# A change to a kernel

A Trainium2 kernel in raw Bass. Each change is traced through the code before it is run; then its result is given, and at the end why.

## The inputs

From the reference program:

~~~python
D_MODEL = 1024
BATCH = 1
SEQ = 128
DEPTH = 2
DEC_BATCH = 1
DEC_SEQ = 256
PAST_LEN = 128
GRID_W = 64
EPS = 1e-6
SSD_HEADS = 16
SSD_HEAD_DIM = 64
D_INNER = SSD_HEADS * SSD_HEAD_DIM
SSD_GROUPS = 2
HEADS_PER_GROUP = SSD_HEADS // SSD_GROUPS
SSD_STATE = 128
SSD_CONV = 3
SSD_CHUNK = 128
CONV_CH = D_INNER + 2 * SSD_GROUPS * SSD_STATE
MLA_HEADS = 16
Q_LORA = 384
KV_LORA = 256
QK_NOPE = 64
ROPE_DIM = 32
V_DIM = 64
ROPE_THETA = 10000.0
Q_BLOCK = 128
ATTN_SCALE = (QK_NOPE + ROPE_DIM) ** -0.5
FFT_GROUPS = 4
FFT_GROUP_W = 256
FFT_W = FFT_GROUPS * FFT_GROUP_W
D_FF = 2816
FFN_CONV = 3
N_BRANCH = 3
OFF_XBC = D_INNER
OFF_DT = OFF_XBC + CONV_CH
OFF_QD = OFF_DT + 2 * SSD_HEADS
OFF_KVD = OFF_QD + Q_LORA
OFF_FFT = OFF_KVD + KV_LORA + ROPE_DIM
IN_COLS = OFF_FFT + FFT_W
kernel_name = "hybrid_ssd_mla_fnet_diffusion_step"
~~~

The reference program's inputs, by name, type and shape:

~~~text
x_prompt: float32 [1, 128, 1024]
x_sample: float32 [1, 256, 1024]
cache_ckv: float32 [1, 2, 128, 256]
cache_kpe: float32 [1, 2, 128, 32]
state_ssm: float32 [1, 2, 2, 16, 64, 128]
c: float32 [1, 1024]
c_ctx: float32 [1024]
w_ada: float32 [2, 1024, 6144]
b_ada: float32 [2, 6144]
g_pre_mix: float32 [2, 1024]
g_post_mix: float32 [2, 1024]
g_pre_ffn: float32 [2, 1024]
g_post_ffn: float32 [2, 1024]
w_in: float32 [2, 1024, 4288]
w_gate: float32 [2, 1024, 3072]
b_gate: float32 [2, 3072]
w_o: float32 [2, 1024, 1024]
conv_ssd_w: float32 [2, 3, 1536]
conv_ssd_b: float32 [2, 1536]
dt_bias: float32 [2, 2, 16]
a_log: float32 [2, 2, 16]
d_skip: float32 [2, 16]
g_ssd_norm: float32 [2, 1024]
w_ssd_out: float32 [2, 1024, 1024]
g_q_norm: float32 [2, 384]
w_q_up: float32 [2, 384, 1536]
g_kv_norm: float32 [2, 256]
w_kv_up: float32 [2, 256, 2048]
w_mla_out: float32 [2, 1024, 1024]
w_fft_out: float32 [2, 1024, 1024]
w_up: float32 [2, 1024, 5632]
conv_ffn_w: float32 [2, 3, 5632]
conv_ffn_b: float32 [2, 5632]
w_down: float32 [2, 2816, 1024]
~~~

## The kernel

This version passes the check below. Parts that the changes do not touch are left out, as marked.

~~~python
from contextlib import ExitStack
import numpy as np
import concourse.bass as bass
from concourse import mybir
F32 = mybir.dt.float32
F32R = mybir.dt.float32r
BF16 = mybir.dt.bfloat16
ALU = mybir.AluOpType
ACT = mybir.ActivationFunctionType
AX = mybir.AxisListType
P = 128
LAYERS = 2
CTX, LAT, PAST = 128, 256, 128
T = CTX + LAT
KEYS = T + PAST
D = 1024
DB = D // P
# ... lines 18 to 23 left out
QB, KVB = QL // P, KVL // P
XBC_B = 12
FF_B = 22
# ... lines 27 to 32 left out
CHUNKS = T // P
PROB = 3 * LAT + CTX
RING = 4
AHEAD = 2
STAGES = {}
TILES = 0
# ... lines 39 to 43 left out
TURNS = TILES // RING
# ... lines 45 to 51 stand in the diff
                      ("b_gate", 24), ("conv_w", 36), ("conv_b", 12), ("ffn_w", 132), ("ffn_b", 44),
# ... lines 53 to 63 left out
class Signal:
    def __init__(self, sem, per_layer):
        self.sem, self.per_layer = sem, per_layer
# ... lines 67 to 73 stand in the diff
    ctx = ExitStack()
    with ctx:
        def sb(name, shape, dt=F32):
            return ctx.enter_context(nc.sbuf_tensor(name, shape, dt))
        def sem(name):
            return ctx.enter_context(nc.semaphore(name))
        def signal(name, per_layer):
            return Signal(sem(name), per_layer)
# ... lines 82 to 90 left out
        coef = sb("coef", [P, 6, DB, 2])
# ... lines 92 to 97 left out
        wide = sb("wide", [P, DB, T])
        mix = sb("mix", [P, DB, T])
        root = sb("root", [P, T])
        rstd = sb("rstd", [P, T])
        conv = sb("conv", [P, AHEAD, T])
        gate = sb("gate", [P, T])
        gated = sb("gated", [P, T])
        kpe = sb("kpe", [96, KEYS])
        low = mix[:, 0:KVB + QB, :]
        ckv = sb("ckv", [P, KVB, KEYS])
        stat = sb("stat", [P, 8])
        region = sb("region", [P, 12 * 1024])
        def view(at, shape):
            n = int(np.prod(shape))
            v = region[:, at:at + n]
            names = [chr(97 + i) for i in range(len(shape))]
            if len(shape) == 1:
                return v
# ... lines 116 to 123 stand in the diff
        b_tok = view(4608, [CHUNKS, 256])
        cb = view(5376, [CHUNKS * 2, P])
        kpe_raw = region[:, 6144:6144 + CTX]
        xdt = view(6912, [2, D])
        decay = view(8960, [2 * HALF, P])
        h_state = view(8960, [2, D])
# ... lines 130 to 139 left out
        rot = conv
        f_ch = view(0, [CHUNKS, GROUPS, 512])
        dft = view(12288 - N_DFT, [N_DFT])
        dts = sb("dts", [P, 9, CHUNKS * 32])
        dta_parts = sb("dta_parts", [P, 3, CHUNKS * 32], BF16)
        tri_bf = sb("tri_bf", [P, 2, P], BF16)
# ... lines 146 to 155 stand in the diff
        def param(name, i=0, n=1):
# ... lines 157 to 159 left out
        ones = const("ones")
# ... lines 161 to 165 left out
        pick = const("pick")
# ... lines 167 to 172 left out
        arrived = [Signal(sem(f"arrived{j}"), 16 * TURNS) for j in range(RING)]
        hi_made = signal("hi_made", TILES)
        lo_made = signal("lo_made", TILES)
        used = signal("used", TILES)
        taken = signal("taken", TILES)
        ready = sem("ready")
        cond_ready = sem("cond_ready")
# ... lines 180 to 195 stand in the diff
        kvq_value = signal("kvq_value", 5)
# ... lines 197 to 204 left out
        silu_done = signal("silu_done", XBC_B + FF_B + DB)
        ag_value = signal("ag_value", FF_B)
        misc_copied = signal("misc_copied", 1)
        cache_in = signal("cache_in", 32)
        params_in = signal("params_in", 16)
        caches_free = signal("caches_free", 1)
# ... lines 211 to 251 left out
        f_ready = signal("f_ready", DB)
# ... lines 253 to 257 left out
        down_taken = signal("down_taken", DB // 2 + DB)
# ... lines 259 to 287 left out
        def squares_at(L, n, i):
            return squares.at(L, sum(NORM_BLOCKS[:n - 1]) + i)
        def settle(eng, mark):
            eng.sem_inc(mark, 1)
        def after(dve):
            settle(dve, dve_marks)
            return dve.engine_nop()
# ... lines 295 to 311 left out
        def ssd(pe, L):
# ... lines 313 to 356 left out
            def rows(u):
                c, g, d = UNITS[u]
                if u >= 2:
                    pe.wait_ge(decay_ready.sem, decay_ready.at(L, u - 1))
                for h in range(HALF):
                    bank = ps[:, 4 + 2 * (u % 2) + h // 4, :]
                    if h % 4 == 0:
                        pe.matmul(bank, ident_bf[:, :], repeat(far_bf[:, d, :], 4), start=True, stop=False)
                    at = c * 32 + d * 16 + g * HALF + h
                    for i in range(3):
                        m = pe.matmul(bank[:, h % 4 * P:(h % 4 + 1) * P],
                                      dta_parts[:, i, at:at + 1].broadcast_to([P, P]), tri_bf[:, d, :],
                                      start=False, stop=(h % 4 == 3 and i == 2))
                m.then_inc(rows_made.sem, 1)
# ... lines 371 to 540 left out
        def gates(L, act, refill, stage, branch):
            def body(t, turn, j, k, i, is_gate):
                refill(L, t, turn, j)
                if is_gate:
                    act.wait_ge(taken.sem, taken.at(L, t + AHEAD))
                    act.activation(gate[:, :], ps[:, 2 * (j % 2), 0:T], ACT.Sigmoid,
                                   bias=param_at("b_gate", i + branch * DB, 1, 0)).then_inc(gate_made.sem, 1)
# ... lines 548 to 563 left out
        def ssd_act(L, act):
# ... lines 565 to 585 left out
            for u, (c, g, d) in enumerate(UNITS):
# ... lines 587 to 591 left out
                for h in range(HALF):
                    at = c * 32 + d * 16 + g * HALF + h
                    m = act.activation(decay[:, u % 2 * HALF + h, :],
                                       ps[:, 4 + 2 * (u % 2) + h // 4, h % 4 * P:(h % 4 + 1) * P], ACT.Exp,
                                       bias=dts[:, 3, at:at + 1])
# ... lines 597 to 639 left out
        def o_hi(L, b):
            nc.scalar.wait_ge(o_ready.sem, o_ready.at(L, 2 * b + 2))
            nc.scalar.activation(y_hi[:, b, :], wide[:, b, :], ACT.Copy).then_inc(y_hi_made.sem, 1)
        def y_los(L, n, value):
            dve = nc.vector
            for k in range(DB):
                dve.wait_ge(y_hi_made.sem, y_hi_made.at(L, n * DB + k + 1))
                dve.tensor_tensor(y_lo[:, k, :], value(k), y_hi[:, k, :].bitcast(F32), ALU.subtract)\
# ... lines 648 to 658 stand in the diff
                dve.wait_ge(used.sem, used.at(L, t + 1))
                bank = ps[:, 2 * (j % 2), 0:T]
                if branch == 0:
                    dve.tensor_tensor(mix[:, i, :], gate[:, :], bank, ALU.mult).then_inc(taken.sem, 1)
                else:
                    dve.wait_ge(mixed.sem, mixed.at(L, i + (1 + (branch - 1) * DB)))
# ... lines 665 to 670 stand in the diff
        def per_chunk(ap):
            return ap.rearrange("p (c n) -> p c n", c=CHUNKS)
        def dt_magnitude(L, dve, link):
            dt, mag = dts[:, 0, :], dts[:, 2, :]
            dve.wait_ge(dt_in.sem, dt_in.at(L, 1))
            link(L, dve.tensor_tensor(per_chunk(dt), per_chunk(dt), repeat(param("dt_bias", 0, 32), CHUNKS), ALU.add))
# ... lines 677 to 867 left out
        def _(pool):
            pool.dma_start(cond[:, :, :], a_cond).then_inc(loaded, 16)
# ... lines 870 to 876 stand in the diff
                elif g == 6:
                    pool.wait_ge(pos_made.sem, pos_made.at(L, DB))
# ... lines 879 to 900 stand in the diff
                pool.dma_start(o_kpe[L], kpe_raw[64:96, :]).then_inc(stored, 16)
                pool.wait_ge(ckv_ready.sem, ckv_ready.at(L, 1))
                settle(pool, pool_marks)
                pool.dma_start(o_ckv[L], ckv[:, :, 0:CTX]).then_inc(stored, 16)
# ... lines 905 to 911 left out
                pool.wait_ge(cache_in.sem, cache_in.at(L, 32))
# ... lines 913 to 920 left out
                pool.tensor_copy(k_t[64:96, :, :], repeat(kpe[64:96, :], HALF)).then_inc(kpe_spread.sem, 1)
                for i in range(HALF):
                    pool.wait_ge(q_rot.sem, q_rot.at(L, 3 * i + 2))
                    settle(pool, pool_marks)
                    q_pe = q_t[64:96, 2 * (i % 4):2 * (i % 4) + 2, :]
                    pool.tensor_tensor(q_pe, q_pe, rot[64:96, :, :], ALU.add).then_inc(q_rot.sem, 1)
                pool.wait_ge(o_made.sem, o_made.at(L, HEADS))
                settle(pool, pool_marks)
# ... lines 929 to 934 stand in the diff
            pool.wait_ge(state_out.sem, LAYERS * 32)
            for j in range(AHEAD):
                pool.wait_ge(arrived[j].sem, 16 * (LAYERS * TURNS + 1))
        @block.tensor
        def _(pe):
# ... lines 940 to 952 left out
            def tile_product(t, j, hi, lo, parts=None, banks=2):
# ... lines 954 to 958 left out
                m.then_inc(used.sem, 1)
            def project(L, stage, hi, lo, parts=None, banks=2):
                def body(t, turn, j, k):
                    tile_in(L, t, 2 if isinstance(k, int) else banks)
                    tile_product(t, j, hi, lo, parts if isinstance(k, int) and k == 0 else None, banks)
                if parts and STAGES[stage][0] % RING == 0:
                    lagged(pe, *STAGES[stage], body)
                else:
                    through(pe, stage, body)
# ... lines 968 to 977 stand in the diff
                        m.then_inc(sums.sem, 1)
            def out_project(L, stage, branch):
                def body(t, turn, j, k):
                    tile_in(L, t)
                    first = isinstance(k, int) and k == 1
                    tile_product(t, j, *((h_hi, h_lo) if j % 2 == 0 else (y_hi, y_lo)),
                                 (y_lo_made, y_lo_made.at(L, branch * DB + 1)) if first else None)
# ... lines 985 to 1008 stand in the diff
            pe.wait_ge(side_used.sem, 2)
# ... lines 1010 to 1022 stand in the diff
                side(L, 4)
                norm_sum(L, 3, mix[:, KVB + QB:, :])
# ... lines 1025 to 1027 left out
                columns(L, 4)
# ... lines 1029 to 1031 left out
                columns(L, 5)
                pe.wait_ge(cols_taken.sem, cols_taken.at(L, 3))
# ... lines 1034 to 1036 left out
                project(L, "f", h_hi, h_lo)
# ... lines 1038 to 1053 stand in the diff
                        pe.wait_ge(down_taken_act.sem, down_taken_act.at(L, 2))
                    project(L, f"up{half}", h_hi, h_lo, None if half else (h_lo_made, h_lo_made.at(L, DB + 1)),
                            banks=4)
                    if half:
                        pe.wait_ge(down_taken.sem, down_taken.at(L, DB // 2))
# ... lines 1059 to 1065 left out
                    for k in range(FF_H):
# ... lines 1067 to 1069 left out
                        for n, b in enumerate(DOWN_LAST[half] if k else fresh + [own] + ups):
                            if k == 0 and b == own:
                                pe.wait_ge(rows_out.sem, rows_out.at(L, 11 + half))
# ... lines 1073 to 1078 left out
                                m.then_inc(down_made.sem, 1)
# ... lines 1080 to 1087 stand in the diff
                act.wait_ge(used.sem, used.at(L, t + 1))
                nxt = (j + AHEAD) % RING
                act.wait_ge(arrived[nxt].sem, arrived[nxt].at(L, 16 * (turn + (j + AHEAD) // RING + 1)))
# ... lines 1091 to 1099 stand in the diff
                act.wait_ge(sums.sem, sums.at(L, n))
                act.activation(root[:, :], ps[:, 7, 0:T], ACT.Sqrt, scale=1.0 / width, bias=eps[:, 0:1])\
                   .then_inc(roots.sem, 1)
# ... lines 1103 to 1115 stand in the diff
                    if k:
                        hi(k - 1)
                hi(DB - 1)
            eps = stat[:, 7:8]
            act.wait_ge(loaded, 48)
            act.wait_ge(ready, 1)
            act.activation(cond_pad[:, :, 0:2], cond[:, :, :], ACT.Silu).then_inc(cond_ready, 1)
            for t in range(AHEAD):
# ... lines 1124 to 1137 stand in the diff
                    act.activation(conv[:, j % 2, :], ps[:, tile_bank(j, 4), 0:T], ACT.Identity,
                                   scale=param_at(w_name, k, 3, 1), bias=param_at(b_name, k, 1, 0))\
                       .then_inc(conv_mid.sem, 1)
                def xbc_silu(j, k):
                    act.wait_ge(conv_done.sem, conv_done.at(L, k + 1))
                    act.activation(xbc[:, k, :], conv[:, j % 2, :], ACT.Silu).then_inc(silu_done.sem, 1)
                def proj(t, turn, j, k):
                    refill(L, t, turn, j)
                    if not (isinstance(k, int) and k < 2):
                        act.wait_ge(silu_done.sem, silu_done.at(L, k - 1))
# ... lines 1148 to 1164 left out
                act.activation(dts[:, 0, :], ps[:, 6, 0:96], ACT.Copy).then_inc(dt_in.sem, 1)
# ... lines 1166 to 1168 left out
                act.activation(dts[:, 4, 0:32], param("a_log", 0, 32), ACT.Exp).then_inc(dt_exp.sem, 1)
                act.wait_ge(kvq_value.sem, kvq_value.at(L, 2))
                act.wait_ge(cache_in.sem, cache_in.at(L, 32))
                for k in range(KVB):
                    act.activation(ckv_hi[:, k, :], ckv[:, k, :], ACT.Copy).then_inc(kvq_hi_made.sem, 1)
                for k in range(QB):
                    square(mix[:, KVB + QB + k, :], low[:, KVB + k, :])
                rows(L, 4)
# ... lines 1177 to 1184 stand in the diff
                    act.wait_ge(y_value.sem, y_value.at(L, k + 1))
                    square(mix[:, k, :], wide[:, k, :])
                through(act, "z", z_tile)
                z_square(DB - 1)
                norm(L, 4, D)
                for k in range(DB):
                    act.wait_ge(y_value.sem, y_value.at(L, DB + k + 1))
                    act.activation(y_hi[:, k, :], wide[:, k, :], ACT.Copy).then_inc(y_hi_made.sem, 1)
                rows(L, 5)
                gates(L, act, refill, "out_ssd", 0)
                L = anew(act, L)
                attention_act(L, act, refill, 0)
# ... lines 1197 to 1204 stand in the diff
                    act.activation(f_ch[:, i // GROUPS, i % GROUPS, :], ps[:, 4 + i % 4, :], ACT.Copy)\
                       .then_inc(ch_taken.sem, 1)
                for b in range(DB):
                    act.wait_ge(pos_made.sem, pos_made.at(L, b + 1))
                    act.activation(y_hi[:, b, :], ps[:, 4 + b % 4, 0:T], ACT.Copy).then_inc(y_hi_made.sem, 1)
                gates(L, act, refill, "out_fft", 2)
                for k in range(DB):
                    act.wait_ge(mixed.sem, mixed.at(L, 1 + DB + k + 1))
                    if k == 0:
# ... lines 1214 to 1235 stand in the diff
                    def finish(j, k, a, i, half=half, base=base):
                        if a:
                            act.wait_ge(conv_done.sem, conv_done.at(L, k + (XBC_B + base + 1)))
                            act.activation(gate[:, :], conv[:, j % 2, :], ACT.Silu).then_inc(silu_done.sem, 1)
                        else:
                            act.wait_ge(ag_value.sem, ag_value.at(L, i + (half * FF_H + 1)))
                            act.activation(y_hi[:, i, :], gated[:, :], ACT.Copy).then_inc(y_hi_made.sem, 1)
                    def up(t, turn, j, k, a, i, half=half, base=base):
                        refill(L, t, turn, j)
                        first = isinstance(k, int)
                        if a and not (first and k < 2):
                            act.wait_ge(silu_done.sem, silu_done.at(L, i + (XBC_B + DB + half * FF_H)))
# ... lines 1248 to 1256 left out
                    for k in range(FF_H - 1):
                        refill(L, t0 + k, (t0 + k) // RING, (t0 + k) % RING)
                    if half == 0:
                        for n in range(1, DB, 2):
                            b = DOWN_LAST[0][n]
                            act.wait_ge(down_made.sem, down_made.at(L, n + 1))
                            act.activation(wide[:, b, :], ps[:, b, 0:T], ACT.Copy).then_inc(down_taken_act.sem, 1)
# ... lines 1264 to 1273 stand in the diff
            def link(L, ins):
# ... lines 1275 to 1277 left out
            def split(L, t, turn, j):
                dve.wait_ge(hi_made.sem, hi_made.at(L, t + AHEAD + 1))
                dve.tensor_tensor(w_lo[:, j % AHEAD, :], raw[:, (j + AHEAD) % RING, :],
                                  w_hi[:, j % AHEAD, :].bitcast(F32), ALU.subtract).then_inc(lo_made.sem, 1)
            def lo_part(out, value, hi):
                return dve.tensor_tensor(out, value, hi.bitcast(F32), ALU.subtract)
            def tick_taken():
                after(dve).then_inc(taken.sem, 1)
            def norm(L, n):
                dve.wait_ge(roots.sem, roots.at(L, n))
                link(L, dve.reciprocal(rstd[:, :], root[:, :]))
            def times_rstd(n, k, src):
                dve.tensor_tensor(wide[:, k, :], src[:, k, :], rstd[:, :], ALU.mult).then_inc(scaled_by.sem, 1)
            def modulate(L, which):
# ... lines 1292 to 1301 stand in the diff
                lo(DB - 1)
            def vector(L, v):
                which, kind = v // 3, v % 3
# ... lines 1305 to 1311 stand in the diff
                if kind == 1:
                    link(L, dve.scalar_tensor_tensor(
                        out=out, in0=mod[:, :, :], scalar=1.0,
                        in1=spread(param(("g_pre_mix", "g_pre_ffn")[which], 0, DB), 2), op0=ALU.add, op1=ALU.mult))
                elif kind == 2:
                    link(L, dve.tensor_tensor(out, mod[:, :, :],
                                              spread(param(("g_post_mix", "g_post_ffn")[which], 0, DB), 2), ALU.mult))
            def add_squares(L, which, k):
                dve.wait_ge(squares.sem, squares_at(L, 4 + which, k + 1))
                if k > 1:
                    dve.wait_ge(added.sem, added.at(L, which * (DB - 1) + k - 1))
                dve.tensor_tensor(mix[:, 0, :], mix[:, 0, :], mix[:, k, :], ALU.add).then_inc(added.sem, 1)
# ... lines 1324 to 1365 left out
                tick_taken()
# ... lines 1367 to 1380 stand in the diff
                    taps(L, k, j, "conv_w", k, None)
# ... lines 1382 to 1385 left out
                split(L, t, t // RING, j)
                dve.wait_ge(misc_copied.sem, misc_copied.at(L, 1))
                bank = ps[:, tile_bank(j, 4), :]
                dve.tensor_tensor(gated[64:96, :], bank[32:64, 0:T], rope[32:64, :], ALU.mult).then_inc(kpe_ready.sem, 1)
                dve.tensor_tensor(kpe[64:96, 0:T], bank[64:96, 0:T], rope[64:96, :], ALU.mult).then_inc(kpe_ready.sem, 1)
                dve.wait_ge(kpe_ready.sem, kpe_ready.at(L, 2))
                tick_taken()
                dve.tensor_tensor(kpe[64:96, 0:T], kpe[64:96, 0:T], gated[64:96, :], ALU.add).then_inc(kpe_ready.sem, 1)
# ... lines 1394 to 1405 left out
                for k in range(KVB):
                    after(dve).then_inc(kvq_value.sem, 1)
                for k in range(KVB):
                    dve.wait_ge(kvq_hi_made.sem, kvq_hi_made.at(L, k + 1))
                    lo_part(ckv_lo[:, k, :], ckv[:, k, :], ckv_hi[:, k, :]).then_inc(kvq_lo_made.sem, 1)
                step_sizes(L, dve, link)
                norm(L, 3)
                for k in range(QB):
                    dve.scalar_tensor_tensor(out=low[:, KVB + k, :], in0=low[:, KVB + k, :], scalar=param("g_q", k),
                                             in1=rstd[:, :], op0=ALU.mult, op1=ALU.mult).then_inc(kvq_value.sem, 1)
                cumulated(L, dve, link)
                for k in range(QB):
                    dve.wait_ge(kvq_hi_made.sem, kvq_hi_made.at(L, KVB + k + 1))
# ... lines 1419 to 1428 stand in the diff
                add_squares(L, 0, DB - 1)
                norm(L, 4)
                for k in range(DB):
                    dve.scalar_tensor_tensor(out=wide[:, k, :], in0=wide[:, k, :], scalar=param("g_ssd", k),
                                             in1=rstd[:, :], op0=ALU.mult, op1=ALU.mult).then_inc(y_value.sem, 1)
# ... lines 1434 to 1439 left out
                through(dve, "f", lambda t, turn, j, k: (split(L, t, turn, j),
                                                        dve.wait_ge(f_ready.sem, f_ready.at(L, k + 1)),
                                                        tick_taken()))
                y_los(L, 2, lambda k: ps[:, 4 + k % 4, 0:T])
# ... lines 1444 to 1464 stand in the diff
                        dve.wait_ge(y_hi_made.sem, y_hi_made.at(L, i + (4 * DB + half * FF_H + 1)))
                        lo_part(y_lo[:, i, :], gated[:, :], y_hi[:, i, :]).then_inc(y_lo_made.sem, 1)
                    def up(t, turn, j, k, a, i, half=half):
                        split(L, t, turn, j)
# ... lines 1469 to 1472 left out
                        else:
                            if not (isinstance(i, int) and i == 0):
                                dve.wait_ge(y_lo_made.sem, y_lo_made.at(L, i + (4 * DB + half * FF_H)))
                            dve.wait_ge(silu_done.sem, silu_done.at(L, i + (XBC_B + DB + half * FF_H + 1)))
# ... lines 1477 to 1485 left out
                    if half == 0:
                        for n in range(0, DB, 2):
                            b = DOWN_LAST[0][n]
                            dve.wait_ge(down_made.sem, down_made.at(L, n + 1))
                            dve.tensor_copy(wide[:, b, :], ps[:, b, 0:T]).then_inc(down_taken.sem, 1)
                    else:
                        dve.wait_ge(down_taken.sem, down_taken.at(L, DB // 2))
                        dve.wait_ge(down_taken_act.sem, down_taken_act.at(L, DB // 2))
                        for n, b in enumerate(DOWN_LAST[1]):
# ... lines 1495 to 1508 stand in the diff
    angle = 2 * np.pi * ((i[:, None] * i[None, :]) % n) / n
    return np.cos(angle) * scale, np.sin(angle) * scale
# ... lines 1511 to 1518 left out
        at, n = CONSTS[name]
# ... lines 1520 to 1555 left out
        def cols(matrix, at, n=P):
# ... lines 1557 to 1575 left out
        for half in range(2):
# ... lines 1577 to 1593 left out
def pack_params(w):
    out = np.zeros((LAYERS, P, N_PARAMS), np.float32)
    def put(name, value):
        at, n = PARAMS[name]
        out[:, :, at:at + n] = value.transpose(1, 0, 2)
    def columns(v):
        return v.reshape(LAYERS, -1, P).transpose(2, 0, 1)
# ... lines 1601 to 1649 left out
~~~

## The check

Each version is built for the chip and then run in the instruction-level simulator with its race detector on. The run must end, and the outputs must be finite and agree with the reference within bounds. A version can fail by a data race, a semaphore race, a deadlock, NaN or inf, wrong values, a read of memory that it has not written, or a refusal by the build. The simulator fills memory that was never written with NaN and refuses most reads of bytes that still belong to an earlier tile. The race detector takes semaphore waits and drains, with what follows from them, as order. Queue order serves between TensorE's matmuls and transposes, except in the row-tile case below; on another engine it does not order a compute instruction's write after an earlier compute instruction's read, whatever the distance. It also counts as data races, when nothing orders them, two engines on one PSUM bank and 32-partition quadrant, reads included; two matmuls from different row tiles of one tiling mode into one bank and quadrant; and two Pool instructions in which different Q7 cores both read or both write the same 16 partitions, the cores being counted from each operand's start partition. A wait on an engine's compute instruction covers its earlier compute instructions. Most reads of SBUF or PSUM bytes last written under another tensor's name are refused, padding included.

## Change 1, to the kernel above

~~~diff
--- before.py
+++ after.py
@@ -45,7 +45,9 @@
 assert TILES % RING == 0
 SIDE = 12
 SIDE_TILES = 4
-SIDE_ARRIVED = [16, 16, 32, 32, 64, 64, 80, 80, 96, 96, 112, 112]
+SIDE_SLOT = [0, 1, 2, 3, 0, 1, 0, 1, 0, 1, 0, 1]
+SIDE_QUEUE = [0, 1, 2, 3, 0, 1, 0, 1, 0, 1, 0, 1]
+SIDE_ARRIVED = [16, 16, 16, 32, 48, 48, 64, 64, 80, 80, 96, 96]
 PARAMS = {}
 N_PARAMS = 0
 for _name, _count in (("b_ada", 48), ("g_pre_mix", 8), ("g_post_mix", 8), ("g_pre_ffn", 8), ("g_post_ffn", 8),
@@ -67,7 +69,7 @@
     def at(self, layer, n):
         return layer * self.per_layer + n
 NORM_BLOCKS = (DB, KVB, QB, DB, DB, DB, DB)
-DOWN_LAST = ((3, 0, 1, 2, 4, 5, 7, 6), (7, 0, 1, 2, 3, 4, 5, 6))
+DOWN_LAST = ((3, 0, 1, 2, 4, 5, 7, 6), (7, 4, 0, 1, 2, 3, 5, 6))
 DVE_LINKS = 57
 def build_program(nc, a_x, a_cond, a_state, a_ckv, a_kpe, a_params, a_consts, a_weights, a_ada,
                   o_x, o_ckv, o_kpe, o_state):
@@ -116,8 +118,9 @@
             return v.rearrange(f"p ({' '.join(names)}) -> p {' '.join(names)}",
                                **dict(zip(names[1:], shape[1:])))
         tok_major = "p k n -> p (k n)"
-        side_slot = [view(0, [SIDE_TILES, 1024]), view(4096, [SIDE_TILES, 1024])]
-        mod_rows = region[:, 12032:12032 + 2 * P]
+        side_slot = [view(4096 * i, [SIDE_TILES, 1024]) for i in range(3)]
+        side_spare = [mix[:, :, :].rearrange(tok_major), ckv[:, :, :].rearrange(tok_major)]
+        last_squares = [conv[:, 0, :], conv[:, 1, :], gate[:, :], gated[:, :]]
         side_three = {4: wide[:, :, :].rearrange(tok_major), 5: view(0, [3 * 1024])}
         side_last = view(11008, [1024])
         xbc = view(0, [XBC_B, T])
@@ -146,10 +149,14 @@
         far_bf = sb("far_bf", [P, 2, P], BF16)
         ident_bf = sb("ident_bf", [P, P], BF16)
         dt_t = gated[0:32, :]
+        def mod_rows(g):
+            if g == 4:
+                return region[:, 12032:12032 + 2 * P]
+            return dts[:, :, :].rearrange("p a b -> p (a b)")[:, g % 2 * 2 * P:(g % 2 + 1) * 2 * P]
         ps = ctx.enter_context(nc.psum_tensor("ps", [P, 8, 512], F32))
         flat = ps[:, :, :].rearrange("p b n -> p (b n)")
         acum_ps = ps[:, 6, 96:96 + 192]
-        mod_cols = ps[:, 4, T:T + 16]
+        mod_cols = [ps[:, 4, T + 16 * i:T + 16 * (i + 1)] for i in range(2)]
         def const(name):
             at, n = CONSTS[name]
             return consts[:, at:at + n] if at < N_KEPT else dft[:, at - N_KEPT:at - N_KEPT + n]
@@ -180,16 +187,17 @@
         pool_marks, pe_marks, dve_marks = sem("pool_marks"), sem("pe_marks"), sem("dve_marks")
         squares = signal("squares", sum(NORM_BLOCKS))
         added = signal("added", 2 * (DB - 1))
-        sums = signal("sums", 7)
+        sums = signal("sums", 6)
         roots = signal("roots", 7)
-        side_in = [Signal(sem(f"side_in{i}"), 112) for i in range(2)]
+        side_in = [Signal(sem(f"side_in{i}"), (96, 96, 16, 32)[i]) for i in range(4)]
         side_used = signal("side_used", SIDE)
         rows_out = signal("rows_out", SIDE)
         cols_made = signal("cols_made", SIDE)
         cols_taken = signal("cols_taken", SIDE // 2)
         cols_used = signal("cols_used", 2)
         scaled_by = signal("scaled_by", 4 * DB)
-        h_value = signal("h_value", 2 * DB)
+        last_summed = signal("last_summed", DB)
+        h_value = signal("h_value", DB)
         h_latent = signal("h_latent", 2 * DB)
         h_hi_made = signal("h_hi_made", 2 * DB)
         h_lo_made = signal("h_lo_made", 2 * DB)
@@ -648,11 +656,13 @@
                    .then_inc(y_lo_made.sem, 1)
         def merge(L, stage, branch):
             dve = nc.vector
-            def body(t, turn, j, k, i, is_gate):
+            def low_weight(t, j):
                 dve.wait_ge(hi_made.sem, hi_made.at(L, t + AHEAD + 1))
                 dve.tensor_tensor(w_lo[:, j % AHEAD, :], raw[:, (j + AHEAD) % RING, :],
                                   w_hi[:, j % AHEAD, :].bitcast(F32), ALU.subtract).then_inc(lo_made.sem, 1)
+            def body(t, turn, j, k, i, is_gate):
                 if is_gate:
+                    low_weight(t, j)
                     dve.wait_ge(gate_made.sem, gate_made.at(L, i + branch * DB + 1))
                     after(dve).then_inc(taken.sem, 1)
                     return
@@ -665,6 +675,7 @@
                     dve.tensor_tensor(gated[:, :], gate[:, :], bank, ALU.mult).then_inc(taken.sem, 1)
                     dve.wait_ge(taken.sem, taken.at(L, t + 1 + AHEAD))
                     dve.tensor_tensor(mix[:, i, :], mix[:, i, :], gated[:, :], ALU.add).then_inc(mixed.sem, 1)
+                low_weight(t, j)
             pairs(dve, stage, body)
             if branch == 0:
                 after(dve).then_inc(mixed.sem, 1)
@@ -870,7 +881,9 @@
             pool.dma_start(consts[:, :], a_consts[:, 0:N_KEPT]).then_inc(loaded, 16)
             pool.dma_start(x[:, :, :], a_x).then_inc(loaded, 16)
             def side_load(L, g):
-                if g == 4:
+                if g < 4:
+                    pool.wait_ge(side_used.sem, side_used.at(L, min(g, 1) + 1))
+                elif g == 4:
                     pool.wait_ge(h_lo_made.sem, h_lo_made.at(L, DB))
                 elif g == 5:
                     pool.wait_ge(y_added.sem, y_added.at(L, 2 * CHUNKS))
@@ -879,22 +892,29 @@
                 else:
                     pool.wait_ge(side_used.sem, side_used.at(L, g + 1))
                 settle(pool, pool_marks)
-                into = side_in[g % 2].sem
-                if g in (4, 5):
+                into = side_in[SIDE_QUEUE[g]].sem
+                if g == 3:
+                    pool.dma_start(side_spare[0], a_ada[L, g, :, 0:3072]).then_inc(into, 16)
+                    pool.dma_start(side_spare[1], a_ada[L, g, :, 3072:4096]).then_inc(into, 16)
+                elif g in (4, 5):
                     pool.dma_start(side_three[g], a_ada[L, g, :, 0:3072]).then_inc(into, 16)
                     pool.dma_start(side_last, a_ada[L, g, :, 3072:4096]).then_inc(into, 16)
                 else:
-                    pool.dma_start(side_slot[g % 2], a_ada[L, g].rearrange("p (i n) -> p i n", i=SIDE_TILES))\
+                    pool.dma_start(side_slot[SIDE_SLOT[g]], a_ada[L, g].rearrange("p (i n) -> p i n", i=SIDE_TILES))\
                         .then_inc(into, 16)
-            with pool.Fori(0, LAYERS) as L:
+            def layer_loads(L):
                 for g in range(4):
                     side_load(L, g)
                 pool.wait_ge(caches_free.sem, caches_free.at(L, 1))
                 settle(pool, pool_marks)
                 pool.dma_start(params[:, :], a_params[L]).then_inc(params_in.sem, 16)
+                pool.dma_start(kpe[64:96, T:KEYS], a_kpe[L]).then_inc(cache_in.sem, 16)
+            layer_loads(0)
+            for L in range(LAYERS):
+                pool.wait_ge(side_used.sem, side_used.at(L, 6))
+                settle(pool, pool_marks)
+                pool.dma_start(ckv[:, :, T:KEYS], a_ckv[L]).then_inc(cache_in.sem, 16)
                 pool.dma_start(h_state[:, :, :], a_state[L]).then_inc(state_in.sem, 16)
-                pool.dma_start(ckv[:, :, T:KEYS], a_ckv[L]).then_inc(cache_in.sem, 16)
-                pool.dma_start(kpe[64:96, T:KEYS], a_kpe[L]).then_inc(cache_in.sem, 16)
                 side_load(L, 4)
                 pool.wait_ge(misc_copied.sem, misc_copied.at(L, 1))
                 settle(pool, pool_marks)
@@ -929,6 +949,8 @@
                 pool.dma_start(dft, a_consts[:, N_KEPT:]).then_inc(dft_in.sem, 16)
                 for g in range(6, SIDE):
                     side_load(L, g)
+                if L + 1 < LAYERS:
+                    layer_loads(L + 1)
             pool.wait_ge(x_ready.sem, x_ready.at(LAYERS, DB))
             pool.dma_start(o_x, x[:, :, :]).then_inc(stored, 16)
             pool.wait_ge(stored, 16 * (2 * LAYERS + 1))
@@ -968,10 +990,12 @@
             def added_sum(L, which):
                 pe.wait_ge(added.sem, added.at(L, (which + 1) * (DB - 1)))
                 pe.matmul(ps[:, 7, 0:T], ones, mix[:, 0, :], start=True, stop=True).then_inc(sums.sem, 1)
-            def norm_sum(L, n, sq, order=None):
+            def norm_sum(L, n, sq, order=None, between={}):
                 blocks = NORM_BLOCKS[n - 1]
                 order = order or range(blocks)
                 for i in range(blocks):
+                    if i in between:
+                        between[i]()
                     pe.wait_ge(squares.sem, squares_at(L, n, i + 1))
                     m = pe.matmul(ps[:, 7, 0:T], ones, sq[:, order[i], :], start=(i == 0), stop=(i == blocks - 1))
                     if i == blocks - 1:
@@ -985,24 +1009,27 @@
                 assert STAGES[stage][0] % 2 == 0
                 through(pe, stage, body)
             def side(L, g):
-                pe.wait_ge(side_in[g % 2].sem, side_in[g % 2].at(L, SIDE_ARRIVED[g]))
+                queue = side_in[SIDE_QUEUE[g]]
+                pe.wait_ge(queue.sem, queue.at(L, SIDE_ARRIVED[g]))
                 for kk in range(DB // 2):
                     for i in range(SIDE_TILES):
-                        if g in (4, 5):
+                        if g == 3:
+                            tile = side_spare[0][:, i * 1024:(i + 1) * 1024] if i < 3 else side_spare[1]
+                        elif g in (4, 5):
                             tile = side_three[g][:, i * 1024:(i + 1) * 1024] if i < 3 else side_last
                         else:
-                            tile = side_slot[g % 2][:, i, :]
+                            tile = side_slot[SIDE_SLOT[g]][:, i, :]
                         m = pe.matmul(ps[32 * i:32 * i + 32, 5 + g % 2, 0:256], cond_pad[:, i % 2 * (DB // 2) + kk, :],
                                       tile[:, kk * 256:(kk + 1) * 256], start=(kk == 0), stop=(kk == DB // 2 - 1))
                 m.then_inc(side_used.sem, 1)
             def columns(L, g):
                 v = g // 2
                 pe.wait_ge(rows_out.sem, rows_out.at(L, g + 1))
-                if v and g % 2 == 0:
-                    pe.wait_ge(cols_taken.sem, cols_taken.at(L, v))
+                if v > 1 and g % 2 == 0:
+                    pe.wait_ge(cols_taken.sem, cols_taken.at(L, v - 1))
                 for p in range(2):
-                    m = pe.matmul(mod_cols[:, 8 * (g % 2) + 4 * p:8 * (g % 2) + 4 * p + 4], mod_rows[:, p * P:(p + 1) * P],
-                                  pick, start=True, stop=True)
+                    m = pe.matmul(mod_cols[v % 2][:, 8 * (g % 2) + 4 * p:8 * (g % 2) + 4 * p + 4],
+                                  mod_rows(g)[:, p * P:(p + 1) * P], pick, start=True, stop=True)
                 m.then_inc(cols_made.sem, 1)
             pe.wait_ge(loaded, 48)
             pe.wait_ge(cond_ready, 2)
@@ -1010,13 +1037,13 @@
             with pe.Fori(0, LAYERS) as L:
                 side(L, 0)
                 side(L, 1)
-                norm_sum(L, 1, wide)
+                pe.wait_ge(caches_free.sem, caches_free.at(L, 1))
                 columns(L, 0)
                 columns(L, 1)
                 side(L, 2)
                 side(L, 3)
                 columns(L, 2)
-                columns(L, 3)
+                norm_sum(L, 1, wide, None, {5: lambda: columns(L, 3)})
                 project(L, "proj", h_hi, h_lo, (h_lo_made, h_lo_made.at(L, 1)), banks=4)
                 dt_turn(pe, L)
                 norm_sum(L, 2, mix[:, KVB + QB:, :])
@@ -1038,16 +1065,16 @@
                 fourier(pe, L)
                 out_project(L, "out_fft", 2)
                 side(L, 6)
+                side(L, 7)
                 project(L, "w_o", y_hi, y_lo, (y_lo_made, y_lo_made.at(L, 3 * DB + 1)))
                 columns(L, 6)
-                side(L, 7)
+                columns(L, 7)
                 added_sum(L, 1)
-                columns(L, 7)
                 side(L, 8)
+                side(L, 9)
+                columns(L, 8)
+                columns(L, 9)
                 norm_sum(L, 6, mix)
-                columns(L, 8)
-                side(L, 9)
-                columns(L, 9)
                 for half in range(2):
                     if half:
                         pe.wait_ge(down_taken.sem, down_taken.at(L, 2))
@@ -1080,8 +1107,12 @@
                         m.then_inc(used.sem, 1)
                     m = pe.matmul(ps[0:1, 6, 510:511], ones[:, 0:1], ones[:, 0:1], start=True, stop=True)
                     m.then_inc(down_made.sem, 1)
-                norm_sum(L, 7, mix, DOWN_LAST[1])
+                pe.wait_ge(down_taken.sem, down_taken.at(L, DB // 2 + DOWN_LAST[1].index(4) + 1))
                 columns(L, 11)
+                for n in range(DB):
+                    pe.wait_ge(squares.sem, squares_at(L, 7, n + 1))
+                    pe.matmul(ps[:, 7, 0:T], ones, last_squares[n % 4], start=(n == 0), stop=(n == DB - 1))\
+                      .then_inc(last_summed.sem, 1)
         @block.scalar
         def _(act):
             def refill(L, t, turn, j):
@@ -1091,9 +1122,9 @@
                 act.activation(w_hi[:, j % AHEAD, :], raw[:, nxt, :], ACT.Copy).then_inc(hi_made.sem, 1)
             def rows(L, g):
                 act.wait_ge(side_used.sem, side_used.at(L, g + 3))
-                if g:
-                    act.wait_ge(cols_made.sem, cols_made.at(L, g))
-                act.activation(mod_rows[:, :], ps[:, 5 + g % 2, 0:2 * P], ACT.Copy).then_inc(rows_out.sem, 1)
+                if g > 1:
+                    act.wait_ge(cols_made.sem, cols_made.at(L, g - 1))
+                act.activation(mod_rows(g), ps[:, 5 + g % 2, 0:2 * P], ACT.Copy).then_inc(rows_out.sem, 1)
             def square(sq, src):
                 act.activation(sq, src, ACT.Square).then_inc(squares.sem, 1)
             def norm(L, n, width):
@@ -1103,13 +1134,17 @@
             def modulate(L, which):
                 def hi(k):
                     n = which * DB + k + 1
-                    act.wait_ge(h_value.sem, h_value.at(L, n))
+                    if k % 2:
+                        act.wait_ge(h_value.sem, h_value.at(L, which * (DB // 2) + k // 2 + 1))
                     act.wait_ge(h_latent.sem, h_latent.at(L, n))
                     act.activation(h_hi[:, k, :], wide[:, k, :], ACT.Copy).then_inc(h_hi_made.sem, 1)
                 for k in range(DB):
                     act.wait_ge(scaled_by.sem, scaled_by.at(L, 2 * which * DB + k + 1))
                     if k == 0:
                         act.wait_ge(cols_used.sem, cols_used.at(L, which + 1))
+                    if k % 2 == 0:
+                        act.activation(wide[:, k, 0:CTX], wide[:, k, 0:CTX], ACT.Identity,
+                                       scale=coef[:, 3 * which, k, 0:1], bias=coef[:, 3 * which + 1, k, 0:1])
                     act.activation(wide[:, k, CTX:T], wide[:, k, CTX:T], ACT.Identity,
                                    scale=coef[:, 3 * which, k, 1:2], bias=coef[:, 3 * which + 1, k, 1:2])\
                        .then_inc(h_latent.sem, 1)
@@ -1124,14 +1159,14 @@
                 act.wait_ge(arrived[t].sem, 16)
                 act.activation(w_hi[:, t, :], raw[:, t, :], ACT.Copy).then_inc(hi_made.sem, 1)
             with act.Fori(0, LAYERS) as L:
+                rows(L, 0)
+                rows(L, 1)
                 for k in range(DB):
+                    if k in (2, 5):
+                        rows(L, (0, 0, 2, 0, 0, 3)[k])
                     act.wait_ge(x_ready.sem, x_ready.at(L, k + 1))
                     square(wide[:, k, :], x[:, k, :])
-                rows(L, 0)
                 norm(L, 1, D)
-                rows(L, 1)
-                rows(L, 2)
-                rows(L, 3)
                 act.wait_ge(params_in.sem, params_in.at(L, 16))
                 modulate(L, 0)
                 def centre(L, j, w_name, b_name, k):
@@ -1177,8 +1212,9 @@
                 norm(L, 3, QL)
                 ssd_act(L, act)
                 def z_tile(t, turn, j, k):
+                    act.wait_ge(used.sem, used.at(L, t + 1))
+                    act.activation(conv[:, j % 2, :], ps[:, 2 * (j % 2), 0:T], ACT.Silu).then_inc(silu_done.sem, 1)
                     refill(L, t, turn, j)
-                    act.activation(conv[:, j % 2, :], ps[:, 2 * (j % 2), 0:T], ACT.Silu).then_inc(silu_done.sem, 1)
                     if k:
                         z_square(k - 1)
                 def z_square(k):
@@ -1197,8 +1233,9 @@
                 attention_act(L, act, refill, 1)
                 gates(L, act, refill, "out_mla", 1)
                 def f_tile(t, turn, j, k):
+                    act.wait_ge(used.sem, used.at(L, t + 1))
+                    act.activation(wide[:, k, :], ps[:, 2 * (j % 2), 0:T], ACT.Copy).then_inc(f_ready.sem, 1)
                     refill(L, t, turn, j)
-                    act.activation(wide[:, k, :], ps[:, 2 * (j % 2), 0:T], ACT.Copy).then_inc(f_ready.sem, 1)
                 through(act, "f", f_tile)
                 for i in range(CHUNKS * GROUPS):
                     act.wait_ge(ch_made.sem, ch_made.at(L, i + 1))
@@ -1214,22 +1251,23 @@
                         act.wait_ge(used.sem, used.at(L, STAGES["w_o"][0]))
                     act.activation(y_hi[:, k, :], mix[:, k, :], ACT.Copy).then_inc(y_hi_made.sem, 1)
                 rows(L, 6)
+                rows(L, 7)
                 def wo_tile(t, turn, j, k):
-                    refill(L, t, turn, j)
+                    act.wait_ge(used.sem, used.at(L, t + 1))
                     if k == 0:
                         act.wait_ge(y_lo_made.sem, y_lo_made.at(L, 4 * DB))
                     square(mix[:, k, :], ps[:, 2 * (j % 2), 0:T])
+                    refill(L, t, turn, j)
                     act.activation(wide[:, k, :], ps[:, 2 * (j % 2), 0:T], ACT.Copy).then_inc(wo_ready.sem, 1)
                 through(act, "w_o", wo_tile)
                 L = anew(act, L)
                 norm(L, 5, D)
-                rows(L, 7)
+                rows(L, 8)
+                rows(L, 9)
                 for k in range(DB):
                     act.wait_ge(x_mid.sem, x_mid.at(L, k + 1))
                     square(mix[:, k, :], x[:, k, :])
-                rows(L, 8)
                 norm(L, 6, D)
-                rows(L, 9)
                 modulate(L, 1)
                 for half in range(2):
                     base = half * FF_B
@@ -1264,10 +1302,13 @@
                     else:
                         for i, b in enumerate(DOWN_LAST[1]):
                             act.wait_ge(down_taken.sem, down_taken.at(L, DB // 2 + i + 1))
-                            square(mix[:, b, :], wide[:, b, :])
+                            if i >= 4:
+                                act.wait_ge(last_summed.sem, last_summed.at(L, i - 3))
+                            square(last_squares[i % 4], wide[:, b, :])
                     t = t0 + FF_H - 1
                     refill(L, t, t // RING, t % RING)
-                norm(L, 7, D)
+                act.wait_ge(last_summed.sem, last_summed.at(L, DB))
+                act.activation(root[:, :], ps[:, 7, 0:T], ACT.Sqrt, scale=1.0 / D, bias=eps[:, 0:1]).then_inc(roots.sem, 1)
         @block.vector
         def _(dve):
             steps = [0]
@@ -1292,10 +1333,14 @@
                 def lo(k):
                     dve.wait_ge(h_hi_made.sem, h_hi_made.at(L, which * DB + k + 1))
                     lo_part(h_lo[:, k, :], wide[:, k, :], h_hi[:, k, :]).then_inc(h_lo_made.sem, 1)
+                times_rstd(L, 0, x)
                 for k in range(DB):
-                    dve.wait_ge(scaled_by.sem, scaled_by.at(L, 2 * which * DB + k + 1))
-                    dve.tensor_scalar(wide[:, k, 0:CTX], wide[:, k, 0:CTX], coef[:, 3 * which, k, 0:1],
-                                      coef[:, 3 * which + 1, k, 0:1], ALU.mult, ALU.add).then_inc(h_value.sem, 1)
+                    if k + 1 < DB:
+                        times_rstd(L, k + 1, x)
+                    if k % 2:
+                        dve.wait_ge(scaled_by.sem, scaled_by.at(L, 2 * which * DB + k + 1))
+                        dve.tensor_scalar(wide[:, k, 0:CTX], wide[:, k, 0:CTX], coef[:, 3 * which, k, 0:1],
+                                          coef[:, 3 * which + 1, k, 0:1], ALU.mult, ALU.add).then_inc(h_value.sem, 1)
                     if k >= 2:
                         lo(k - 2)
                 lo(DB - 2)
@@ -1305,7 +1350,7 @@
                 dve.wait_ge(cols_made.sem, cols_made.at(L, 2 * v + 2))
                 out = coef[:, 3 * which + (1, 0, 2)[kind], :, :]
                 m = dve.tensor_tensor(out if kind == 0 else mod[:, :, :],
-                                      mod_cols.rearrange("p (k s) -> p k s", s=2),
+                                      mod_cols[v % 2].rearrange("p (k s) -> p k s", s=2),
                                       spread(param("b_ada", v * DB, DB), 2), ALU.add)
                 m.then_inc(cols_taken.sem, 1)
                 dve.wait_ge(cols_taken.sem, cols_taken.at(L, v + 1))
@@ -1367,14 +1412,13 @@
             for _ in range(DB):
                 after(dve).then_inc(x_ready.sem, 1)
             with dve.Fori(0, LAYERS) as L:
-                norm(L, 1)
                 dve.wait_ge(params_in.sem, params_in.at(L, 16))
+                dve.wait_ge(cols_made.sem, cols_made.at(L, 4))
                 settle(dve, dve_marks)
                 vector(L, 0)
-                for k in range(DB):
-                    times_rstd(L, k, x)
                 vector(L, 1)
                 after(dve).then_inc(cols_used.sem, 1)
+                norm(L, 1)
                 modulate(L, 0)
                 def conv_tile(t, turn, j, k):
                     split(L, t, turn, j)
@@ -1419,10 +1463,10 @@
                     lo_part(q_lo[:, k, :], low[:, KVB + k, :], q_hi[:, k, :]).then_inc(kvq_lo_made.sem, 1)
                 ssd_dve(L, dve, link)
                 def z_tile(t, turn, j, k):
-                    split(L, t, turn, j)
                     dve.wait_ge(silu_done.sem, silu_done.at(L, XBC_B + k + 1))
                     dve.tensor_tensor(wide[:, k, :], wide[:, k, :], conv[:, j % 2, :], ALU.mult).then_inc(y_value.sem, 1)
                     tick_taken()
+                    split(L, t, turn, j)
                     if k >= 2:
                         add_squares(L, 0, k - 1)
                 through(dve, "z", z_tile)
@@ -1444,21 +1488,21 @@
                 merge(L, "out_fft", 2)
                 y_los(L, 3, lambda k: mix[:, k, :])
                 def wo_tile(t, turn, j, k):
+                    if k:
+                        add_squares(L, 1, k)
                     split(L, t, turn, j)
                     dve.wait_ge(wo_ready.sem, wo_ready.at(L, k + 1))
                     tick_taken()
-                    if k:
-                        add_squares(L, 1, k)
                 through(dve, "w_o", wo_tile)
                 norm(L, 5)
                 residual(L, 0, x_mid)
                 dve.wait_ge(x_mid.sem, x_mid.at(L, DB))
+                dve.wait_ge(cols_made.sem, cols_made.at(L, 10))
+                settle(dve, dve_marks)
                 vector(L, 3)
-                norm(L, 6)
-                for k in range(DB):
-                    times_rstd(L, k, x)
                 vector(L, 4)
                 after(dve).then_inc(cols_used.sem, 1)
+                norm(L, 6)
                 modulate(L, 1)
                 for half in range(2):
                     def ag_lo(i, half=half):
@@ -1495,14 +1539,14 @@
                             dve.wait_ge(down_made.sem, down_made.at(L, DB + n + 1))
                             dve.tensor_tensor(wide[:, b, :], wide[:, b, :], ps[:, b, 0:T], ALU.add)\
                                .then_inc(down_taken.sem, 1)
+                    if half:
+                        vector(L, 5)
+                        after(dve).then_inc(caches_free.sem, 1)
                     t = t0 + FF_H - 1
                     split(L, t, t // RING, t % RING)
-                dve.wait_ge(down_taken.sem, down_taken.at(L, DB // 2 + DB))
                 norm(L, 7)
-                vector(L, 5)
                 residual(L, 1, x_ready)
                 dve.wait_ge(x_ready.sem, x_ready.at(L, 2 * DB))
-                after(dve).then_inc(caches_free.sem, 1)
             assert steps[0] == DVE_LINKS, steps
 def dft(n, scale):
     i = np.arange(n)
~~~

### Trace

1. Hunks in order.
   - Side tables: new `SIDE_SLOT`, `SIDE_QUEUE`, `SIDE_ARRIVED`. `DOWN_LAST[1]` moves block 4 to second place.
   - Views: third region slot (8192:12288), `side_spare` over `mix` and `ckv`, `last_squares` over `conv`, `gate`, `gated`. `mod_rows(g)` moves to `dts` except g=4. `mod_cols` is doubled in bank 4.
   - Signals: `sums` 6, four `side_in`, `last_summed`, `h_value` halved.
   - `merge`: the low weight part moves after the evacuation.
   - Pool: python layer loop, early next-layer loads, later `ckv` and `h_state` loads.
   - PE: new order of sides, columns and norm sums; last norm through `last_squares`.
   - ACT: row order, half of the context modulation, refills after evacuations.
   - DVE: modulate interleaved, vectors earlier, `caches_free` earlier, splits later.

2. Side counts. Queue 0 carries g=0,4,6,8,10 with 1,2,1,1,1 DMAs: 16, 48, 64, 80, 96. Queue 1 carries 1,5,7,9,11: the same. Queue 2 gives 16 and queue 3 gives 32. These equal `SIDE_ARRIVED` and the per-layer (96, 96, 16, 32). Each wait needs everything its queue has issued so far, and reloads of slots 0 and 1 follow `side_used`, so no early engine increments can stand in.

3. Slot reuse into layer 1. `pe.wait_ge(side_used.sem, 2)` shows an initial 2. For L=1, g=0 waits 13 (side 10 done) and g=1..3 wait 14 (side 11 done). Slots 0 and 1 are therefore free. Is slot 2, at 8192:12288, free during the FFN? Its printed users (`h_state`, `decay`, `dft`, `side_last`) belong to earlier stages. Could `y_hi` lie there? It holds 11 blocks of 384 4-byte words, 4224 words, which exceeds 4096, and 0:8192 holds side slots in the FFN. Lines 130-139 are left out.

4. Side 3 in `mix` (8·384 = 3072 words) and `ckv` (2·512 = 1024 words). Column ranges 0:3072 and 3072:4096 match, and the PE reads tiles 0..2 and then the spare. For layer 1 the load waits for side 11, which follows `norm_sum(L, 6, mix)` on the PE, and the last squares no longer use `mix`. Does `ckv` still feed the `o_ckv` store? The printed `stored` wait is only at the end, and any earlier one would lie in lines 905-911 or 913-920, left out. The earlier layout also rewrote `ckv` in layer 1, so this is an unseen place, not a finding.

5. Cache loads. `ckv[:, :, T:KEYS]` and `h_state` wait `side_used.at(L, 6)`, meaning side 3 (and side 2) finished. `kpe` goes earlier, behind `caches_free`. `cache_in.at(0, 32)` needs kpe and ckv of layer 0. The layer-1 kpe DMA is issued after Pool's own wait for 32, so it cannot help meet it. At L=1 the value is 64, the sum of all four.

6. `mod_rows` in `dts`. Slots are 0:256 and 256:512 of 864 words. Rows g≥2 wait `cols_made` g-1, so columns g-2 have read the slot. Rows 0 and 1 of layer 1 have no such wait. They wait `side_used` from `side(1, 0)`, which the PE issues after columns 10 and 11, so that wait covers those reads. Rows 5 overwrites `dts` at 256:512: ACT has by then waited `y_value` 2·DB, after `ssd_dve`, so those values are spent. Row 4, made while `dts` is live, keeps 12032:12288. `dts[:, 0]` and `dts[:, 4]` are rewritten after the PE has gone on to proj, past columns 3.

7. Bank 4. Columns 2,3 no longer wait for vector 0. Can DVE read bank 4 while the PE writes it? DVE now waits `cols_made.at(L, 4)` before vector 0, so all four writes precede. The next PE write there is in `ssd`, after proj and so behind `h_lo_made`. Columns 8 waits `cols_taken.at(L, 3)`, and DVE holds vector 3 until `cols_made` 10: again disjoint. Vector 4 ends before `h_lo_made` DB+1, which up0 waits for, so columns 10 follow it if they stand in the left-out FFN lines.

8. Columns 11 waits `DB//2 + 2` for `down_taken`: index of 4 in (7,4,...) is 1, so DVE has read block 4. Its later evacuations use other banks until vector 5, which needs `cols_made` 12. Columns 0 of layer 1 waits `caches_free`, raised after vector 5. Its layer-0 value of 1 was needed by Pool already, so an initial increment exists.

9. Last norm. ACT writes n=0..3 to four buffers; n=4 waits `last_summed` 1, n=7 waits 4. The PE waits each square and increments each time. Earlier DVE reads of `conv`, `gate`, `gated` precede `down_taken`, which ACT waits for. ACT's own reads of conv and gated were acknowledged through DVE as well. Bank 7's block is evacuated first (`down_taken` first count), before the first square. Root waits 8. `sums` users are n=1..6, six increments; `roots` stays at seven.

10. Layer-head cycle check. ACT: rows 0, rows 1, squares 0,1, rows 2, squares 2..4, rows 3, squares 5..7. PE: sides 0,1, columns 0,1, sides 2,3, columns 2, five sums, columns 3, three sums. Rows 2 needs `cols_made` 1, rows 3 needs 2; columns 3 needs rows 3, which ACT reaches after five squares. The side loads need only step 3's waits. DVE sits at `cols_made` 4 after finishing its previous residual, so `x_ready` is already full. No cycle.

11. Modulate. Even k: ACT writes context then latent, and the `h_latent` wait covers both. Odd k: DVE writes context; ACT waits `which*4 + k//2 + 1`, namely 1..4 and 5..8. The total of 8 matches `h_value`. At trip k DVE has already issued `times_rstd(k+1)`, and `lo(k-2)` waits `hi(k-2)`, done in ACT's trip k-1, which needs scaled k. At the end `lo(6)` and `lo(7)` follow hi 6 and 7. `coef` is guarded by `cols_used`.

12. Evacuation before refill. In z, f and w_o ACT waits `used.at(L, t + 1)` directly, so the bank is complete. The low part for t+2 still waits `hi_made`, which follows `used` t+1. In w_o, `add_squares` k waits square k, which needs PE tile k, whose low part came two tiles earlier. `merge` likewise waits `used` before the bank, and the low weight part follows. z's conv slot was released by `z_square(k-2)`.

13. Back half. Sides 6,7 precede w_o, and rows 6,7 need `cols_made` 5 and 6, already met. Side 8 follows columns 6 (rows 6 has read bank 5); side 9 follows columns 7. Rows 8 comes after norm 5, whose sum the PE issues before side 8. No cycle.

14. Earlier `caches_free`: params are overwritten after vector 5. Printed reads afterwards are norm 7 and the residual; the residual body is left out, but the scaled gains go through `coef`. `DVE_LINKS` keeps its number, as link calls only move.

15. Weighing: no printed line leaves an unordered access or a cycle. The riskiest new access is side 3 of layer 1 in `mix` and `ckv`, closed for `mix` by the `side_used` wait for side 11; the `ckv` store order rests on left-out lines. The forecast is a pass.

Verdict before the run: it passes the check (chance of passing: 79 in 100).

### Result

The version passed the check. It also gave the right result on a Trainium2 chip.

## Why change 1 passed

A near version failed with a data race:

~~~text
PsumBankConflict: PSUM bank conflict (core 0): PE WRITE(ps) and the earlier DVE READ(ps) both use PSUM bank 4, partitions 0-31, and nothing orders them: the earlier instruction is DVE instruction #996 and engine PE is only synchronized with DVE instructions through #995.
Prior Instruction I-9833 : DVE TensorTensor wait:S[cols_made]>=R[DVE_tmp_7923] out=[dt.float32@mod_set:[[16, 128], [1, 16]]] in=[dt.float32@ps_set+2448:[[4096, 128], [1, 16]], dt.float32@params_set+40:[[413, 128], [1, 8], [0, 2]]] op=AluOpType.add  update:S[cols_taken]++1
[cut]
~~~

From that version to this one:

~~~diff
--- before.py
+++ after.py
@@ -1038,4 +1038,5 @@
                 side(L, 0)
                 side(L, 1)
+                pe.wait_ge(caches_free.sem, caches_free.at(L, 1))
                 columns(L, 0)
                 columns(L, 1)
~~~

The place that could most easily have broken is PSUM bank 4 at the layer boundary. The change moves `norm_sum(L, 1, wide)` behind the first columns. Before, it stood ahead of `columns(L, 0)`, and its `squares` waits led through ACT's `x_ready` wait to DVE's residual, which came after `vector(L, 5)`.

`columns` has no guard of its own there: `if v > 1 and g % 2 == 0` skips v = 0. ACT's rows 0 waits only for side 0, and the loads of sides 0 to 3 wait only on `side_used`.

The near version's message names the DVE read: `ps_set+2448` is 4·512 + 384 + 16, so `mod_cols[1]`, and `params_set+40` is v = 5. The PE write is likely the next layer's columns 0, into `mod_cols[0]`. The columns differ, but the message counts bank and partitions, and the Trainium skill's PSUM page states the same bank-and-quadrant rule. PE was ordered only through DVE #995, likely the last evacuation, reached by the `squares` waits.

`pe.wait_ge(caches_free.sem, caches_free.at(L, 1))` closes it: DVE raises that signal with `after(dve)` behind `vector(L, 5)`, so the read is finished.

The trace in hindsight. The forecast was right. Step 8 decided it: "Columns 0 of layer 1 waits `caches_free`, raised after vector 5" is the line whose absence fails in the near version. Step 15 ranked the `mix` and `ckv` load as riskiest instead, and step 10's PE list leaves out that `caches_free` wait.

Step 3's list of printed users of 8192:12288 is incomplete: `xdt`, at 6912:8960, and `mod_rows(4)`, at 12032:12288, overlap that slot too. Step 2 is loose where it says that reloads of slots 0 and 1 follow `side_used`: side 6 reloads slot 0 behind a wait for `pos_made`. Neither slip changes the forecast.

Steps 3, 4 and 14 rested on left-out lines (`y_hi`'s place, the `ckv` store, the residual body), and step 8 inferred the initial `caches_free` increment. The pass settles these for the check's rules, and the chip run gave the right result.

To carry over. When a sum whose waits also ordered a PSUM bank's last reader is moved later, find the last reader of that bank from the previous layer and the wait that now orders the first TensorE write after it, even when the columns differ.
